# A change to a kernel

A Trainium2 kernel in Tile. Each change is traced through the code before it is run; then its result is given, and at the end why.

## The inputs

From the reference program:

~~~python
D_MODEL = 1024
BATCH = 1
SEQ = 256
DEPTH = 2
LRU_WIDTH = D_MODEL // 2
LRU_HEADS = 8
LRU_HEAD_DIM = LRU_WIDTH // LRU_HEADS
CONV_WIDTH = 4
LRU_C = 8.0
RWKV_WIDTH = D_MODEL // 2
RWKV_HEAD_DIM = 64
RWKV_HEADS = RWKV_WIDTH // RWKV_HEAD_DIM
DECAY_LORA = 64
AAA_LORA = 64
GATE_LORA = 128
RWKV_IN = 3 * RWKV_WIDTH + DECAY_LORA + AAA_LORA + GATE_LORA
EVEN_IN = 2 * LRU_WIDTH + RWKV_IN
GN_EPS = 64e-5
DIFF_HEAD_DIM = 64
DIFF_HEADS = D_MODEL // (2 * DIFF_HEAD_DIM)
DIFF_V_DIM = 2 * DIFF_HEAD_DIM
QKV_DIM = 2 * DIFF_HEADS * 2 * DIFF_HEAD_DIM + DIFF_HEADS * DIFF_V_DIM
ROPE_DIM = DIFF_HEAD_DIM // 4
ROPE_THETA = 500000.0
Q_BLOCK = 128
FFN_DIM = 2816
N_EXPERTS = 8
TOP_K = 2
EXPERT_DIM = 3584
RMS_EPS = 1e-6
kernel_name = 'hybrid_rglru_rwkv7_diffattn_moe'
F32 = jnp.float32
~~~

The reference program's inputs, by name, type and shape:

~~~text
x: float32 [1, 256, 1024]
positions: int32 [1, 256]
e_ln_mix: float32 [1, 1024]
e_w_in: float32 [1, 1024, 2816]
e_conv_w: float32 [1, 4, 512]
e_conv_b: float32 [1, 512]
e_gate_a_w: float32 [1, 8, 64, 64]
e_gate_a_b: float32 [1, 512]
e_gate_x_w: float32 [1, 8, 64, 64]
e_gate_x_b: float32 [1, 512]
e_lru_lambda: float32 [1, 512]
e_shift_mu: float32 [1, 1792]
e_w0: float32 [1, 512]
e_w2: float32 [1, 64, 512]
e_a0: float32 [1, 512]
e_a2: float32 [1, 64, 512]
e_g2: float32 [1, 128, 512]
e_k_k: float32 [1, 512]
e_k_a: float32 [1, 512]
e_r_k: float32 [1, 8, 64]
e_gn_w: float32 [1, 512]
e_gn_b: float32 [1, 512]
e_w_out: float32 [1, 1024, 1024]
e_ln_ffn: float32 [1, 1024]
e_ffn_gate: float32 [1, 1024, 2816]
e_ffn_up: float32 [1, 1024, 2816]
e_ffn_down: float32 [1, 2816, 1024]
o_ln_mix: float32 [1, 1024]
o_w_qkv: float32 [1, 1024, 3072]
o_q_norm: float32 [1, 64]
o_k_norm: float32 [1, 64]
o_lambda_q1: float32 [1, 64]
o_lambda_k1: float32 [1, 64]
o_lambda_q2: float32 [1, 64]
o_lambda_k2: float32 [1, 64]
o_subln: float32 [1, 128]
o_w_o: float32 [1, 1024, 1024]
o_ln_ffn: float32 [1, 1024]
o_router: float32 [1, 1024, 8]
o_moe_gate: float32 [1, 8, 1024, 3584]
o_moe_up: float32 [1, 8, 1024, 3584]
o_moe_down: float32 [1, 8, 3584, 1024]
~~~

## The kernel

This version passes the check below. Parts that the changes do not touch are left out, as marked.

~~~python
import itertools
import math
from contextlib import ExitStack
import numpy as np
import concourse.bass as bass
import concourse.bacc as bacc
import concourse.tile as tile
from concourse import mybir
from concourse.bass_utils import run_bass_kernel_spmd
F32 = mybir.dt.float32
F32R = mybir.dt.float32r
I32 = mybir.dt.int32
U8 = mybir.dt.uint8
AF = mybir.ActivationFunctionType
ALU = mybir.AluOpType
AX = mybir.AxisListType
PSUM = bass.MemoryType.PSUM
D = 1024
T = 256
NE = 8
FFN = 2816
ED = 3584
LAMBDA_INIT = 0.8 - 0.6 * math.exp(-0.3)
RMS_EPS = 1e-6
GN_EPS = 64e-5
C_DECAY = math.exp(-0.5)
NEG = -1.0e30
CAP = 96
CAPS = (96, 96, 96, 96, 96, 64, 64, 64)
BATCHES = ((0,), (5, 1), (2, 6), (3, 4), (7,))
UNITS = (256, 256, 256, 128)
NR3 = 3
PC = {}
_n = 0
for _name, _w in (("ln0", 8), ("ln1", 8), ("ln2", 8), ("ln3", 8), ("mu", 14), ("w0", 4), ("a0", 4), ("k_k", 4),
                  ("k_a", 4), ("r_k", 4), ("gn_w", 4), ("gn_b", 4), ("cw", 16), ("cb", 4),
                  ("ba", 4), ("bx", 4), ("lam", 4), ("qg", 1), ("kg", 1), ("sub", 1)):
    PC[_name] = (_n, _w)
    _n += _w
NPC = _n
CF = {"ident": (0, 128), "blk2": (128, 2), "iota8": (130, 8), "freq": (138, 8), "su": (146, 128),
      "ones": (274, 128), "blk": (402, 128), "iota": (530, 128), "caus": (658, 256), "id32": (914, 32)}
NCF = 946
NCF0 = 146
LEVELS = (1, 2, 4, 8, 16)
NCI = 256 + 32 * len(LEVELS)
def _shape_constants():
    p = np.arange(128)[:, None]
    j = np.arange(128)[None, :]
    cf = np.zeros((128, NCF), np.float32)
    def put(name, v):
        a, w = CF[name]
        cf[:, a:a + w] = v
    put("ident", p == j)
    put("su", p < j)
    put("ones", 1.0)
    put("blk", p // 64 == j // 64)
    put("blk2", p // 64 == np.arange(2)[None, :])
    put("iota8", np.arange(8)[None, :])
    freq = np.float32(500000.0) ** (-np.arange(0, 16, 2, dtype=np.float32) / np.float32(16))
    put("freq", freq[None, :])
    put("iota", j + 1)
    put("id32", p % 32 == np.arange(32)[None, :])
    caus = np.zeros((128, 256), np.float32)
    caus[:, 128:] = np.where(j <= p, 0.0, NEG)
    put("caus", caus)
    ci = np.zeros((128, NCI), np.int32)
    ci[:, 0:128] = p < j
    ci[:, 128:256] = p <= j
    r, j = p % 32, np.arange(32)[None, :]
# ... lines 71 to 77 stand in the diff
def body(tc, I, out, stop=None):
    nc = tc.nc
    V, S, G, PE = nc.vector, nc.scalar, nc.gpsimd, nc.tensor
    with ExitStack() as ctx:
        def pool(st, name, bufs, **k):
            return st.enter_context(tc.tile_pool(name=name, bufs=bufs, reuse_waits="tile", **k))
        consts = pool(ctx, "consts", 1)
        resid = pool(ctx, "resid", 1)
        raws = [(pool(ctx, "raw", 2), "raw")] * 2
        nraw = [0]
        xr = resid.tile([128, 2, D], F32, name="x")
        for t in range(2):
            nc.sync.dma_start(xr[:, t, :], I["x"][:, t, :])
        cf = consts.tile([128, NCF], F32, name="cf")
        pc = consts.tile([128, NPC], F32, name="pc")
        ci = consts.tile([128, NCI], U8, name="ci")
        nc.sync.dma_start(cf[:, :NCF0], I["cf"][:, :NCF0])
        def C(name):
            a, w = CF[name]
            return cf[:, a:a + w]
        def P(name, i=None):
            a, w = PC[name]
            return pc[:, a:a + w] if i is None else pc[:, a + i:a + i + 1]
        ident = C("ident")
        def split(hi, lo, src, E=V):
            S.activation(hi, src, AF.Copy)
            E.tensor_tensor(lo, src, hi.bitcast(F32), op=ALU.subtract)
        wps = [pool(ctx, "wp", 3)] * 3
        nw = [0]
        def load(src, n=2048):
            pl, tag = raws[nraw[0] % len(raws)]
            raw = pl.tile([128, 2048], F32, name="raw", tag=tag)
            nraw[0] += 1
            nc.sync.dma_start(raw[:, :n], src)
            return raw
        def hi_lo():
            pl = wps[nw[0] % len(wps)]
            nw[0] += 1
            w = pl.tile([128, 2, 1024], F32R, name="w")
            return w[:, 0], w[:, 1]
        def wsplit(raw, i):
            hi, lo = hi_lo()
            split(hi, lo, raw[:, i * 1024:(i + 1) * 1024])
            return hi, lo
        def wtile(src, parts, n=2048):
            raw = load(src, n)
            return [wsplit(raw, i) for i in range(parts)]
        class Stream:
            def __init__(self, srcs):
                self.srcs, self.raws, self.used = iter(srcs), [], 0
            def load_to(self, n):
                while len(self.raws) < n:
                    self.raws.append(load(next(self.srcs)))
            def next(self):
                self.used += 1
                self.load_to(self.used)
                return self.raws[self.used - 1]
        def mm(o, l, r, start=True, stop=True):
            PE.matmul(o, l, r, start=start, stop=stop, skip_group_check=True)
        def mm3(o, lh, rh, start, stop):
            mm(o, lh[0], rh[0], start, False)
            mm(o, lh[0], rh[1], False, False)
            mm(o, lh[1], rh[0], False, stop)
        def mm6(prods, start, stop):
            for n, (o, l, r) in enumerate(prods):
                mm(o, l[0], r[0], start and all(o is not q[0] for q in prods[:n]), False)
                mm(o, l[1], r[0], False, False)
            for n, (o, l, r) in enumerate(prods):
                mm(o, l[0], r[1], False, stop and all(o is not q[0] for q in prods[n + 1:]))
        def rsqrt_steps(pl, x, n, name):
            y = pl.tile([128, n], I32, name=name + "y")
            t = pl.tile([128, n], F32, name=name + "t")
            V.tensor_scalar(y, x.bitcast(I32), -0.5, 1597463007.0, op0=ALU.mult, op1=ALU.add)
            yf = y.bitcast(F32)
            for _ in range(3):
# ... lines 153 to 167 left out
        def x_part(hT, ps, tag, h, gain, ks=None):
            for k in (range(4 * h, 4 * h + 4, 2) if ks is None else ks):
                p = ps.tile([128, 2, T], F32, name=tag)
                for a in range(2):
                    for t in range(2):
                        PE.transpose(p[:, a, t * 128:(t + 1) * 128],
                                     xr[:, t, (k + a) * 128:(k + a + 1) * 128], ident)
                for a in range(2):
                    g = P(gain, k + a)
                    hi = hT[0][:, k + a, :]
                    if len(hT) == 1 and a == 1:
                        V.tensor_scalar(hi, p[:, a, :], g, None, op0=ALU.mult)
                        continue
                    S.activation(hi, p[:, a, :], AF.Copy, scale=g)
                    if len(hT) == 2:
                        V.scalar_tensor_tensor(hT[1][:, k + a, :], p[:, a, :], g, hi.bitcast(F32),
                                               op0=ALU.mult, op1=ALU.subtract)
# ... lines 185 to 195 left out
        def add_half(acc, h):
            w = slice(h * 512, (h + 1) * 512)
            for t in range(2):
                V.tensor_tensor(xr[:, t, w], acc[t], xr[:, t, w], op=ALU.add)
        def tok_steps(acc, aT, ks, wt, start, stop):
            for n, k in enumerate(ks):
                hi, lo = wt[n // 2]
                w = slice((n % 2) * 512, (n % 2 + 1) * 512)
                for t in range(2):
                    tt = slice(t * 128, (t + 1) * 128)
                    mm3(acc[t], (aT[0][:, k, tt], aT[1][:, k, tt]), (hi[:, w], lo[:, w]),
# ... lines 207 to 210 left out
        def run(g):
            for _ in g:
# ... lines 213 to 226 left out
        with ExitStack() as st:
            one = pool(st, "m_one", 1)
            psw = pool(st, "m_psw", 2, space=PSUM)
            pse = pool(st, "m_pse", 2, space=PSUM)
            psi = [pool(st, f"m_psi{i}", 1, space=PSUM) for i in range(2)]
            psc = pool(st, "m_psc", 2, space=PSUM)
# ... lines 233 to 247 left out
            for a in range(2):
                if a:
                    nc.sync.dma_start(pc, I["pc"])
                nc.sync.dma_start(raw0[:, a * 1024:(a + 1) * 1024], I["w_in"][0][:, a * 1024:(a + 1) * 1024])
            with tc.tile_pool(name="m_n", bufs=1) as tp:
# ... lines 253 to 267 left out
                p = psw.tile([128, 128], F32, name="pw")
                for _ in range(NWARM):
                    mm(p, ident, ident)
                n0, n1 = norm0(0), norm0(1)
                for _ in range(4):
                    next(n0)
                together(n0, n1)
                wt0 = [hi_lo() for _ in range(2)]
# ... lines 276 to 281 left out
                pk = [(psc if k % 2 else pse).tile([128, 2, T], F32, name="pc" if k % 2 else "pe") for k in range(4)]
# ... lines 283 to 306 left out
            def proj(i):
# ... lines 308 to 310 left out
                p = psw.tile([128, T], F32, name="pw")
# ... lines 312 to 320 left out
            lora = one.tile([128, 3, 512], F32, name="lora")
            nc.sync.dma_start(lora, I["lora"])
# ... lines 323 to 331 left out
            V.memset(cdec, -0.5 * C_DECAY)
            zero = one.tile([128, 128], F32, name="zero")
            V.memset(zero, 0.0)
            def shifted(dst, p, i):
                S.activation(dst, p, AF.Copy, scale=omu[:, i:i + 1])
                V.scalar_tensor_tensor(dst[:, 1:], p[:, :T - 1], P("mu", i), dst[:, 1:],
                                       op0=ALU.mult, op1=ALU.add)
            early = ExitStack()
            ab = pool(early, "m_ab", 1, side="right")
            ABs, Xs, R64s, Gs = [], [], [], []
            id32 = C("id32")
            for i in range(4):
                t_ = ab.tile([128, 2, 2, 2, 2, 128], F32, name=f"AB{i}")
                G.memset(t_, 0.0)
                ABs.append(t_)
                t_ = ab.tile([128, 4, 128], F32, name=f"G{i}")
                G.memset(t_, 0.0)
                Gs.append(t_)
            for i in range(2):
                t_ = ab.tile([128, len(LEVELS), 4, 32], F32, name=f"X{i}")
                for c in range(4):
                    G.tensor_copy(t_[:, :, c, :], id32[:, None, :].to_broadcast([128, len(LEVELS), 32]))
                Xs.append(t_)
                t_ = ab.tile([64, 4, 64], F32, name=f"R64{i}")
                G.memset(t_, 0.0)
                R64s.append(t_)
            G.tensor_tensor(s_, s_, y, op=ALU.mult)
            s2 = dcol(4)
            G.tensor_tensor(s2, s_, s_, op=ALU.mult)
            q_ = dcol(4)
            G.memset(q_, 1.0 / 17.0)
            for c in (15.0, 13.0, 11.0, 9.0, 7.0, 5.0, 3.0, 1.0):
                G.tensor_tensor(q_, q_, s2, op=ALU.mult)
                G.tensor_scalar(q_, q_, 1.0 / c, None, op0=ALU.add)
            G.tensor_tensor(q_, q_, s_, op=ALU.mult)
            sp4, nsp4 = dcol(4), dcol(4)
            G.tensor_scalar(sp4, q_, 2.0, None, op0=ALU.mult)
            G.tensor_tensor(sp4, sp4, y2, op=ALU.add)
            G.tensor_scalar(sp4, sp4, 4.0, None, op0=ALU.mult)
            G.tensor_scalar(nsp4, sp4, -1.0, None, op0=ALU.mult)
            wa = one.tile([128, T], F32, name="wa")
            xg = one.tile([128, T], F32, name="xg")
            def low_rank():
                p = [psw.tile([128, T], F32, name="pw") for _ in range(2)]
                for n, k in enumerate(K_ORDER):
                    w = slice(k * 128, (k + 1) * 128)
                    for i in range(2):
                        for part in range(2):
                            mm(p[i], wt0[i][0][:, w], hT[part][:, k, :], n == 0 and part == 0, False)
                    if n % 2:
                        yield
                for i in range(2):
                    for k in range(8):
                        mm(p[i], wt0[i][1][:, k * 128:(k + 1) * 128], hT[0][:, k, :], False, k == 7)
                    yield
                shifted(wa, p[0], 0)
                S.activation(wa[0:64], wa[0:64], AF.Tanh)
                shifted(xg, p[1], 1)
                S.activation(xg, xg, AF.Tanh, scale=0.5)
                V.tensor_scalar(xg, xg, 0.5, 0.5, op0=ALU.mult, op1=ALU.add)
            gw = one.tile([128, 2, 4, 128], F32, name="gw")
            yT = (one.tile([128, 8, T], F32R, name="yThi"), one.tile([128, 8, T], F32R, name="yTlo"))
            osb = one.tile([128, 2, 8, 64], F32, name="osb")
            mask = ci[:, 0:256][:, None, :].to_broadcast([128, 2, 256])
            st_ = [{} for _ in range(4)]
            def elem(hp):
                d = st_[hp]
                cs = slice(hp * 128, (hp + 1) * 128)
                k0 = wk.tile([128, T], F32, name="k0")
                shifted(k0, (yield from proj(2 + 3 * hp)), 6 + hp)
                r0 = wk.tile([128, T], F32, name="r0")
                shifted(r0, (yield from proj(3 + 3 * hp)), 2 + hp)
# ... lines 404 to 411 stand in the diff
                S.activation(ta, pd[:, 1, :], AF.Tanh, bias=a0h[:, hp:hp + 1], scale=0.5)
                S.activation(w, w, AF.Exp, bias=cdec, scale=-0.5 * C_DECAY)
                yield
                Wc = wk.tile([128, 2, 129], F32, name="Wc", bufs=1)
                Wi = wk.tile([128, 2, 128], F32, name="Wi", bufs=1)
                mid = wk.tile([128, 3], F32, name="mid", bufs=4)
                for t in range(2):
                    V.tensor_tensor_scan(Wi[:, t, :], w[:, t * 128:(t + 1) * 128], zero, 1.0,
                                         op0=ALU.mult, op1=ALU.add)
                V.tensor_copy(mid[:, 0:2], Wi[:, :, 63])
                V.reciprocal(Wc[:, :, 0], mid[:, 0:2])
                for t in range(2):
                    S.activation(Wc[:, t, 1:], Wi[:, t, :], AF.Copy, scale=Wc[:, t, 0:1])
                V.tensor_tensor(mid[:, 2:3], Wc[:, 0, 128:129], mid[:, 1:2], op=ALU.mult)
                V.reciprocal(Wi, Wc[:, :, 1:])
                sq = wk.tile([128, T], F32, name="tmp")
                S.activation(sq, k0, AF.Square, scale=P("k_k", hp))
                pn = pse.tile([128, 2, T], F32, name="pe")
                for t in range(2):
                    mm(pn[:, 0, 2 * t:2 * t + 2], sq[:, t * 128:(t + 1) * 128], C("blk2"))
                yield
                kss = wk.tile([128, 4], F32, name="kss")
                V.tensor_scalar(kss, pn[:, 0, 0:4], 1e-24, None, op0=ALU.max)
# ... lines 435 to 440 stand in the diff
                       rnb[:, 2 * t:2 * t + 2, :].rearrange("p a b -> p (a b)"), ident)
                kk = wk.tile([128, 2, 128], F32, name="kk", bufs=1)
                V.scalar_tensor_tensor(kk.rearrange("p a b -> p (a b)"), k0, P("k_k", hp), pn[:, 0, :],
                                       op0=ALU.mult, op1=ALU.mult)
                yield
                ar = wk.tile([128, 2, 2, 128], F32, name="ar", bufs=4)
                V.scalar_tensor_tensor(ar[:, 0], kk, -1.0, Wc[:, :, 0:128], op0=ALU.mult, op1=ALU.mult)
                V.tensor_tensor(ar[:, 1], r0.rearrange("p (a b) -> p a b", a=2), Wc[:, :, 1:], op=ALU.mult)
                bw = wk.tile([128, 2, 128], F32, name="bw")
                ta3 = ta.rearrange("p (a b) -> p a b", a=2)
                V.scalar_tensor_tensor(bw, ta3, 1.0, kk, op0=ALU.add, op1=ALU.mult)
                V.scalar_tensor_tensor(bw, bw, 0.5, Wi, op0=ALU.mult, op1=ALU.mult)
                tk = wk.tile([128, T], F32, name="tmp")
                S.activation(tk, ta, AF.Identity, scale=kah[:, hp:hp + 1], bias=okah[:, hp:hp + 1])
                V.tensor_tensor(k0, k0, tk, op=ALU.mult)
                kw = wk.tile([128, 2, 128], F32, name="kw")
                V.tensor_tensor(kw, k0.rearrange("p (a b) -> p a b", a=2), Wi, op=ALU.mult)
                yield
                qb = wk.tile([128, T], F32, name="tmp")
                V.scalar_tensor_tensor(qb, r0, P("r_k", hp), k0, op0=ALU.mult, op1=ALU.mult)
                pb = pse.tile([128, 2, T], F32, name="pe")
                mm(pb[:, 0, :], C("blk"), qb)
                b_ = one.tile([128, T], F32, name=f"bon{hp}")
                V.tensor_tensor(b_, pb[:, 0, :], v0, op=ALU.mult)
                yield
                d.update(v0=v0, bw=bw, kw=kw, ar=ar, mid=mid, bon=b_)
            def ptile(hp):
                return psi[hp % 2].tile([128, 4, 128], F32, name="pi")
            def ctile():
                return psc.tile([128, 4, 128], F32, name="pc")
            def scores(hp):
                d = st_[hp]
                bw, kw, ar, v0 = d["bw"], d["kw"], d["ar"], d["v0"]
                AB = ABs[hp]
                for l, lhs in enumerate((bw, kw)):
                    pas = [ctile() for _ in range(2)]
                    for t in range(2):
                        for h in range(2):
                            hs = slice(h * 64, (h + 1) * 64)
                            mm(pas[h][:, 2 * t:2 * t + 2, :], lhs[hs, t, :], ar[hs, :, t, :])
                    for h in range(2):
                        V.copy_predicated(AB[:, l, h].rearrange("p t a j -> p t (a j)"), mask,
                                          pas[h].rearrange("p (t a) j -> p t (a j)", t=2))
                    yield
                pt = ctile()
                for n, a in enumerate((v0[:, 0:128], v0[:, 128:256], bw[:, 0, :], kw[:, 0, :])):
                    PE.transpose(pt[:, n, :], a, ident)
                tok = ab.tile([128, 4, 128], F32, name="tok", bufs=4)
                S.activation(tok, pt, AF.Copy)
                d["tok"] = tok
                yield
            def inverse(hp):
                q = hp % 2
                R64, Gt = R64s[q], Gs[hp]
                nl = len(LEVELS)
                def blk(i, n=32):
                    return slice(i * n, (i + 1) * n)
                def AT(c, rows, cols):
                    return ABs[hp][rows, 0, c // 2, c % 2, 0, cols]
                def blocks_mm(lhs, rhs):
                    p = ptile(hp)
                    for c in range(4):
                        for i in range(4):
                            mm(p[blk(i), c, 0:32], lhs(c, blk(i)), rhs(c, blk(i)))
                    return p[:, :, 0:32]
                R = None
                for n in range(nl):
                    Xp = blocks_mm(lambda c, b: AT(c, b, b), lambda c, b: id32[b] if n == 0 else R[b, c, :])
                    om = ci[:, 256 + 32 * n:288 + 32 * n][:, None, :].to_broadcast([128, 4, 32])
                    X = Xs[q][:, n]
                    V.copy_predicated(X, om, Xp)
                    yield
# ... lines 513 to 595 left out
                                 AF.Copy)
                    yield
            def gnorm(hp):
                o4 = osb[:, :, 2 * hp:2 * hp + 4, :]
                st8 = wk.tile([128, 2, 2, 4], F32, name="gst")
                mu_, va_ = st8[:, 0], st8[:, 1]
                V.tensor_reduce(mu_, o4, axis=AX.X, op=ALU.add)
                V.tensor_scalar(mu_, mu_, 1.0 / 64, None, op0=ALU.mult)
                o2 = wk.tile([128, 2, 4, 64], F32, name="o2", bufs=1)
                V.tensor_tensor(o4, o4, mu_[:, :, :, None].to_broadcast([128, 2, 4, 64]), op=ALU.subtract)
                S.activation(o2, o4, AF.Square)
                V.tensor_reduce(va_, o2, axis=AX.X, op=ALU.add)
                V.tensor_scalar(va_, va_, 1.0 / 64, GN_EPS, op0=ALU.mult, op1=ALU.add)
                rs = rsqrt(wk, va_.rearrange("p a b -> p (a b)"), 8, "gn")
                V.tensor_tensor(o4, o4, rs.rearrange("p (a b) -> p a b", a=2)[:, :, :, None]
                                .to_broadcast([128, 2, 4, 64]), op=ALU.mult)
                pg = pse.tile([128, 2, T], F32, name="pe")
                for q in range(2):
                    for t in range(2):
                        PE.transpose(pg[:, q, t * 128:(t + 1) * 128],
                                     o4[:, t, 2 * q:2 * q + 2, :].rearrange("p a b -> p (a b)"), ident)
                pu = pse.tile([128, 2, T], F32, name="pe")
                for q in range(2):
                    mm(pu[:, q, :], lora[:, 2, (hp + q) * 128:(hp + q + 1) * 128], xg)
                for q in range(2):
                    hq = hp + q
                    y_ = wk.tile([128, T], F32, name="tmp")
                    S.activation(y_, pg[:, q, :], AF.Identity, scale=P("gn_w", hq), bias=P("gn_b", hq))
                    V.tensor_tensor(y_, y_, st_[hq]["bon"], op=ALU.add)
                    V.tensor_tensor(y_, y_, pu[:, q, :], op=ALU.mult)
                    split(yT[0][:, 4 + hq, :], yT[1][:, 4 + hq, :], y_)
            hv_ = one.tile([128, 4, T], F32, name="hv")
            def lru(j):
                xc = wk.tile([128, T], F32, name="xc", bufs=1)
                tav = wk.tile([128, T], F32, name="tav", bufs=1)
                txv = wk.tile([128, T], F32, name="txv", bufs=1)
                av = wk.tile([128, T], F32, name="av", bufs=1)
                p = yield from proj(14 + j)
                S.activation(xc, p, AF.Identity, scale=P("cw", 12 + j), bias=P("cb", j))
                for s in range(1, 4):
                    V.scalar_tensor_tensor(xc[:, s:], p[:, :T - s], P("cw", 4 * (3 - s) + j), xc[:, s:],
                                           op0=ALU.mult, op1=ALU.add)
                yield
                pgt = psw.tile([128, 2, T], F32, name="pw")
                for g in range(2):
                    mm(pgt[:, g, :], gw[:, g, j, :], xc)
                S.activation(tav, pgt[:, 0, :], AF.Tanh, scale=0.5, bias=bah[:, j:j + 1])
                S.activation(txv, pgt[:, 1, :], AF.Tanh, scale=0.5, bias=bxh[:, j:j + 1])
                S.activation(av, tav, AF.Exp, scale=nsp4[:, j:j + 1], bias=nsp4[:, j:j + 1])
                S.activation(tav, tav, AF.Tanh, scale=sp4[:, j:j + 1], bias=sp4[:, j:j + 1])
                a2 = wk.tile([128, T], F32, name="tmp2")
                V.tensor_tensor(a2, av, av, op=ALU.mult)
                V.scalar_tensor_tensor(tav, a2, 1.0, tav, op0=ALU.add, op1=ALU.mult)
                V.scalar_tensor_tensor(xc, txv, 1.0, xc, op0=ALU.add, op1=ALU.mult)
                yield
                S.activation(tav, tav, AF.Sqrt)
                V.scalar_tensor_tensor(xc, xc, 0.5, tav, op0=ALU.mult, op1=ALU.mult)
                V.tensor_tensor_scan(hv_[:, j, :], av, xc, 0.0, op0=ALU.mult, op1=ALU.add)
                yield
            def lru_gate(*js):
              for j in js:
                p = yield from proj(18 + j)
                g2 = wk.tile([128, T], F32, name="tmp2")
                S.activation(g2, p, AF.Square)
                V.tensor_scalar(g2, g2, 0.044715, 1.0, op0=ALU.mult, op1=ALU.add)
                V.tensor_tensor(g2, g2, p, op=ALU.mult)
                S.activation(g2, g2, AF.Tanh, scale=math.sqrt(2.0 / math.pi))
                V.scalar_tensor_tensor(g2, g2, 1.0, p, op0=ALU.add, op1=ALU.mult)
                V.scalar_tensor_tensor(g2, g2, 0.5, hv_[:, j, :], op0=ALU.mult, op1=ALU.mult)
                split(yT[0][:, j, :], yT[1][:, j, :], g2)
                yield
            hT1 = new_hT()
# ... lines 668 to 678 stand in the diff
                yield from low_rank()
                wt1.append(wsplit(raw1, 1))
                for hp in range(4):
                    yield from elem(hp)
                    yield from scores(hp)
                    if hp == 0:
                        nc.sync.dma_start(gw, I["gates"])
            def tail(g, name):
                yield from g
            def norm_of(hp):
                gnorm(hp)
                yield
            over = set()
            todo = {"h": (heads(), ())}
            for hp in range(4):
                todo["abcd"[hp]] = tail(inverse(hp), f"i{hp}"), (f"h{hp}",) + ((f"i{hp - 2}",) if hp > 1 else ())
                todo["0123"[hp]] = tail(chain(hp), f"c{hp}"), (f"i{hp}",)
            todo["n"] = norm_of(0), ("c0", "c1")
            todo["f"] = seq(lru(0), lru(1), lru(2), lru(3)), ("h0",)
            todo["g"] = lru_gate(0, 1, 2, 3), ("l0",)
            todo["o"] = out_half(0), ("g3",)
            used = []
            def step(n):
                g, need = todo[n]
                if n == "g" and min(used.count("g") // 4, 3) > used.count("f") // 6 - 1:
                    return False
                if not over.issuperset(need):
                    return False
                if next(g, todo) is todo:
                    del todo[n]
# ... lines 709 to 716 stand in the diff
                    over.add("l0")
                elif n == "g" and cnt == 16:
                    over.add("g3")
                elif n in "0123" and cnt == 7:
                    over.add("c" + n)
                return True
            late_ = []
            for n in PLAN:
                late_.append(n)
                k = 0
                while k < len(late_):
                    m = late_[k]
                    if m not in todo:
                        late_.pop(k)
                    elif m not in late_[:k] and step(m):
                        late_.pop(k)
                        k = 0
                    else:
                        k += 1
            while any(n not in "fgo" for n in todo):
                for n in list(todo):
                    if n in todo:
                        step(n)
            early.close()
            raws = raws + [(pool(ctx, "raw2", 5, side="right"), "raw")] * 5
            wps = wps + [pool(ctx, "wp2", 1, side="right")]
            nraw[0] = nw[0] = 0
            gnorm(2)
            used.append("N")
            for n in "fgo":
                while n in todo:
                    step(n)
            run(out_half(1))
            pass
            hT = hT1
        if stop == "mix":
            return dump()
        ranks = [0] * NE
        def expert_weights():
            def rows(m, r, u):
                per = 8 if m == "m_gu" else 4
                e = ranks[r]
                for i in range(per * u, per * u + (per if UNITS[u] == 256 else per // 2)):
                    yield I[m][e, i] if isinstance(e, int) else I[m][bass.ds(e, 1), i].rearrange("e p n -> (e p) n")
            last = None
            for r in itertools.chain(*BATCHES):
                for u in range(len(UNITS)):
                    yield from rows("m_gu", r, u)
                    if last:
                        yield from rows("m_down", *last)
                    last = r, u
            yield from rows("m_down", *last)
        rout = pool(ctx, "rout", 1)
        raw5 = pool(ctx, "raw5", 2)
        mid_st = ctx.enter_context(ExitStack())
        tabp = pool(mid_st, "tabp", 1)
        def tables():
            rows = tabp.tile([128, 5, 64], F32, name="rows")
            nc.scalar.dma_start(rows, I["rows"].broadcast_to([128, 5, 64]))
            posi = tabp.tile([128, 2], I32, name="posi")
            nc.scalar.dma_start(posi, I["pos"])
            posf = tabp.tile([128, 2], F32, name="posf")
            V.tensor_copy(posf, posi)
            ang = tabp.tile([128, 2, 8], F32, name="ang")
            for t in range(2):
                V.tensor_scalar(ang[:, t, :], C("freq"), posf[:, t:t + 1], None, op0=ALU.mult)
            rk = tabp.tile([128, 2, 8], F32, name="rk")
            MAGIC = 12582912.0
            V.tensor_scalar(rk, ang, 1.0 / (2 * math.pi), MAGIC, op0=ALU.mult, op1=ALU.add)
            V.tensor_scalar(rk, rk, MAGIC, None, op0=ALU.subtract)
            c1 = 6.28125
            c2 = float(np.float32(np.round((2 * math.pi - c1) * 2 ** 21) / 2 ** 21))
# ... lines 789 to 839 left out
        with ExitStack() as st:
# ... lines 841 to 862 left out
            def down(acc, h, c):
# ... lines 864 to 867 left out
                tok_mm(acc, fT, range(4 * c, min(4 * c + 4, 22)), wt, c == 0, c == 5)
            acc = [psa.tile([128, 512], F32, name=f"acc{t}") for t in range(2)]
            for j in range(11):
# ... lines 871 to 881 left out
                if j >= 2 and j % 2 == 0:
                    down(acc, 0, j // 2 - 1)
            hT = new_hT()
            ss2 = ssp.tile([128, 2, 2], F32, name="ss")
            for h in range(2):
                if h == 1:
                    acc = [psa.tile([128, 512], F32, name=f"acc{t}") for t in range(2)]
                for c in range(0 if h else 5, 6):
                    down(acc, h, c)
                add_half(acc, h)
                x_part(hT, pst, "pt", h, "ln2")
# ... lines 893 to 895 left out
        with ExitStack() as st:
# ... lines 897 to 908 left out
            def qkv(j):
                pq = [psq.tile([128, 512], F32, name="pq") for _ in range(2)]
# ... lines 911 to 967 left out
            def soft(h):
# ... lines 969 to 971 left out
                ps_ = [pss.tile([128, 384], F32, name="pt") for _ in range(2)]
                for t in range(2):
                    for c in range(2):
                        cs = slice(c * 64, (c + 1) * 64)
                        mm(ps_[c][:, cols[t]], qT[0][cs, h, t * 128:(t + 1) * 128], qT[1][cs, h, :128 * (t + 1)])
# ... lines 977 to 1032 left out
            acc = [[None, None], [None, None]]
            def w_o(h, wt, kh, t, b0=0):
                tt = slice(t * 128, (t + 1) * 128)
                for b, (hi, lo) in enumerate(wt, b0):
                    k = 4 * kh + 2 * b
                    mm6([(acc[h][t], (oT[0][:, k + i, tt], oT[1][:, k + i, tt]),
                          (hi[:, i * 512:(i + 1) * 512], lo[:, i * 512:(i + 1) * 512])) for i in range(2)],
                        k == 0, k == 6)
            def added(h, t):
                w = slice(h * 512, (h + 1) * 512)
                V.tensor_tensor(xr[:, t, w], acc[h][t], xr[:, t, w], op=ALU.add)
# ... lines 1044 to 1076 left out
            def warm(n):
                p = ps.tile([128, 512], F32, name="pa")
                for _ in range(n):
                    mm(p, cr[:, 0, :], oT[0][:, 0:2, :])
            def stagger(gens):
# ... lines 1082 to 1086 left out
                for g in live:
                    for _ in g:
                        pass
            d0, d1 = {}, {}
            def first_out():
                for h in range(2):
                    acc[h] = [psq.tile([128, 512], F32, name="pq") for _ in range(2)]
# ... lines 1094 to 1104 left out
                todo2["wxyz"[n]] = [weigh(2 * n), [str(2 * n), str(2 * n + 1), "vV"[n // 2]] + (["wxyz"[n - 2]] if n > 1 else [])]
            length = dict(q=20, k=7, Q=20, K=7, v=10, V=10, o=4)
            length.update({c: 3 for c in "01234567wxyz"})
            count2 = {c: 0 for c in length}
            used2 = []
            def step2(c):
                if any(count2[x] < length[x] for x in todo2[c][1]):
                    return False
                next(todo2[c][0])
                count2[c] += 1
                used2.append(c)
                return True
            late_ = []
            for c in PLAN2:
                late_.append(c)
                k = 0
                while k < len(late_):
                    m = late_[k]
                    if count2[m] == length[m]:
                        late_.pop(k)
                    elif m not in late_[:k] and step2(m):
                        late_.pop(k)
                        k = 0
                    else:
                        k += 1
            while any(count2[c] < length[c] for c in length):
                for c in length:
                    if count2[c] < length[c]:
                        step2(c)
            for g, _ in todo2.values():
                assert next(g, g) is g
            pass
            rT = one.tile([128, 8, T], F32, name="rT", tag="qT0")
            ss3 = ssp.tile([128, 2, 2], F32, name="ss")
            pp = pso.tile([128, 3, NE], F32, name="po")
            wt = [wtile(I["w_o"][2 * h + 1], 2) for h in range(2)]
            ms = ExitStack()
            ms.enter_context(tc.manual_schedule())
            a_ = nraw[0] % len(raws)
            raws = [(raw5, "raw")] * 2 + raws[a_:] + raws[:a_] + [(hTp, "hThi"), (hTp, "hTlo")]
            nraw[0] = 0
            W = Stream(expert_weights())
            W.load_to(11)
            pl = [None, None]
            w_o(0, wt[0], 1, 0)
            added(0, 0)
            S.activation(ge[:, 0, :], xr[:, 0, 0:2], AF.Silu)
            pl[0] = psq.tile([128, 512], F32, name="pq")
            w_o(1, wt[1], 1, 0)
            turned(0, 0)
            squared(0, 0)
            added(1, 0)
            w_o(0, wt[0], 1, 1)
            turned(1, 0)
            squared(1, 0)
            logits(0, 0)
            added(0, 1)
            pl[1] = psq.tile([128, 512], F32, name="pq")
            w_o(1, wt[1][:1], 1, 1)
            logits(1, 0)
            turned(0, 1)
            first = top2(0)
            for _ in range(5):
                next(first)
            squared(0, 1)
            w_o(1, wt[1][1:], 1, 1, 1)
            added(1, 1)
            logits(0, 1)
            turned(1, 1)
            squared(1, 1)
            run(first)
# ... lines 1176 to 1189 stand in the diff
        mid_st.close()
        with ExitStack() as st:
            wk = pool(st, "e_wk", 2)
            raws = raws + [(wps[0], "w")] * 3 + [(wps[3], "w")] + [(pool(st, "raw3", NR3), "raw")] * NR3
            psg = pool(st, "e_psg", 1, space=PSUM)
            psd = pool(st, "e_psd", 1, space=PSUM)
            ps = pool(st, "e_ps", 3, space=PSUM)
            xa = wk.tile([128, 2, D], F32, name="xa", bufs=1)
            ln3 = P("ln3")
            def ranking():
                V.scalar_tensor_tensor(key, slot[:, 2, :], 8.0, C("iota8"), op0=ALU.mult, op1=ALU.subtract)
                V.memset(key[:, 0:1], 1.0e6)
                V.max(key8, key)
                V.max_index(rank, key8, key)
                V.tensor_copy(key8, rank)
                V.tensor_tensor(perm, key8[:, :, None].to_broadcast([128, NE, NE]),
                                C("iota8")[:, None, :].to_broadcast([128, NE, NE]), op=ALU.is_equal)
                ordered(slot2, slot, 3)
            def read_ranks():
                for r in range(1, NE):
                    ranks[r] = nc.values_load(rank[0:1, r:r + 1].bitcast(I32), engines=[mybir.EngineType.SP],
                                              min_val=0, max_val=NE - 1)
            def ordered(dst, src, n):
                V.tensor_tensor(pjk[:, :n], src[:, :, None, :].to_broadcast([128, n, NE, NE]),
                                perm[:, None, :, :].to_broadcast([128, n, NE, NE]), op=ALU.mult)
                V.tensor_reduce(dst, pjk[:, :n], axis=AX.X, op=ALU.add)
            def onehot(batch, caps, base):
                n = sum(caps)
                oh = wk.tile([128, 2, 2 * CAP], F32, name="oh", bufs=2)
                ohs = wk.tile([128, 2, 2 * CAP], F32, name="ohs", bufs=1)
                for t in range(2):
                    o = 0
                    for r, cap in zip(batch, caps):
                        sl = (slot2 if ranked else slot)[:, t, r:r + 1]
                        iot = C("iota")[:, :cap]
                        if base is not None:
                            V.tensor_scalar(oh[:, t, o:o + cap], iot, float(base + CAPS[r]), sl, op0=ALU.add,
                                            op1=ALU.is_equal)
                        else:
                            V.tensor_scalar(oh[:, t, o:o + cap], iot, sl, None, op0=ALU.is_equal)
                        o += cap
                    V.tensor_scalar(ohs[:, t, :n], oh[:, t, :n], rs3[:, t:t + 1], None, op0=ALU.mult)
                return oh, ohs
            def gather(xg, ohs, k, n):
                p = ps.tile([128, 2, 2 * CAP], F32, name="pt")
                for i in range(2):
                    for t in range(2):
                        mm(p[:, i, :n], xr[:, t, (k + i) * 128:(k + i + 1) * 128], ohs[:, t, :n], t == 0, t == 1)
                S.activation(xg[:, k, :n], p[:, 0, :n], AF.Copy, scale=ln3[:, k:k + 1])
                V.tensor_scalar(xg[:, k + 1, :n], p[:, 1, :n], ln3[:, k + 1:k + 2], None, op0=ALU.mult)
            def back(oT, oh, caps):
                p = ps.tile([128, 2, 2, 128], F32, name="pt")
                o = 0
                for a, cap in enumerate(caps):
                    for t in range(2):
                        PE.transpose(p[:cap, a, t, :], oh[:, t, o:o + cap], ident)
                    S.activation(oT[:cap, a], p[:cap, a], AF.Copy)
                    if cap == 64:
                        V.tensor_copy(oT[64:128, a], p[:64, a])
                    o += cap
            def hidden(W, G, n, xs):
                p = psg.tile([128, 3, 512], F32, name="gu")
                per = 256 // n
                for k in range(8):
                    if k % per == 0:
                        w = W.next()
                    for g in range(G):
                        for c in range(4):
                            o = (k % per * 4 + c) * 2 * n
                            mm(p[32 * c:32 * c + 32, g, :2 * n], xs(k, g), w[:, o:o + 2 * n], k == 0, k == 7)
                sg = wk.tile([128, 3, 256], F32, name="sg", bufs=1)
                S.activation(sg[:, :G, :n], p[:, :G, :n], AF.Silu)
# ... lines 1262 to 1294 left out
            def give_back(r, a, dn, G, oT, fresh, done):
# ... lines 1296 to 1298 left out
                for h in range(2):
# ... lines 1300 to 1307 left out
                    for p0, np_, c0, wd, src in parts:
                        cs = slice(c0, c0 + wd)
                        split(yh[p0:p0 + np_, cs], yl[p0:p0 + np_, cs], src)
# ... lines 1311 to 1400 left out
            cnt = nc.values_load(cint[0:1, 0:1], min_val=0, max_val=T + CAP)
            with tc.If(cnt > CAP):
                for over in (0, CAP):
                    experts(over, Stream(expert_weights()))
def _pack(inputs):
# ... lines 1406 to 1424 left out
    tiles = [w[:, 2560:2688], w[:, 2688:2816]]
# ... lines 1426 to 1460 left out
    put("ln1", cols(f["e_ln_ffn"][0]))
# ... lines 1462 to 1473 left out
    A["pc"] = pcv
    lora = np.zeros((128, 3, 512), np.float32)
    lora[0:64, 0] = f["e_w2"][0]
    lora[64:128, 1] = f["e_a2"][0]
    lora[:, 2] = f["e_g2"][0]
    A["lora"] = lora
# ... lines 1480 to 1495 left out
    I = {k: nc.dram_tensor(k, v.shape, mybir.dt.from_np(v.dtype), kind="ExternalInput").ap() for k, v in A.items()}
# ... lines 1497 to 1501 left out
~~~

## The check

Each version is built for the chip and then run in the instruction-level simulator with its race detector on. The run must end, and the outputs must be finite and agree with the reference within bounds. A version can fail by a data race, a semaphore race, a deadlock, NaN or inf, wrong values, a read of memory that it has not written, or a refusal by the build. The simulator fills memory that was never written with NaN and refuses most reads of bytes that still belong to an earlier tile. Tile gives a tile its slot at its first write; tiles of one tag take their slots in the order in which the code first writes them, while other ready work may be reordered; a deadlock over slots is found when the kernel is built. The race detector takes semaphore waits and drains, with what follows from them, as order. Queue order serves between TensorE's matmuls and transposes, except in the row-tile case below; on another engine it does not order a compute instruction's write after an earlier compute instruction's read, whatever the distance. It also counts as data races, when nothing orders them, two engines on one PSUM bank and 32-partition quadrant, reads included; two matmuls from different row tiles of one tiling mode into one bank and quadrant; and two Pool instructions in which different Q7 cores both read or both write the same 16 partitions, the cores being counted from each operand's start partition. A wait on an engine's compute instruction covers its earlier compute instructions. Most reads of SBUF or PSUM bytes last written under another tensor's name are refused, padding included.

## Change 1, to the kernel above

~~~diff
--- before.py
+++ after.py
@@ -71,7 +71,7 @@
     for n, b in enumerate(LEVELS):
         ci[:, 256 + 32 * n:288 + 32 * n] = (r // (2 * b) == j // (2 * b)) & (r % (2 * b) >= b) & (j % (2 * b) < b)
     return cf, ci
-PLAN = "hhhhhhhhhhhhhhhhhhhhhhhhaahhhhhhaahaahhaaahhhhahhhbbbahhabhhhhhhbhaa0hb0h0h0hhhhfbhcbbfhfbfb0fhfcfhfchhhhb0ffffhhchbcb1111hcfcc1fgchhfffchf1hhccgcgg1hdgdf0ddddggfddgdfc2222gg2dd22ddd333ggff333f3ggggooooonoooN"
+PLAN = "hhhhhhhhhhhhhhhhhhhhhhhhhaahhhhhhaahaahhaaahhhhhahhhbbbahhabhhhhhhbhaa0hb0h0hh0hhhhfbhcbbfhfbfb0fhfcfhfchhhhb0ffffhhchbcb1111hcfcc1fgchffhhfchf1hhccgcgg1hdgdf0ddddggfddgdfc2222gg2dd22ddd333ggff333f3ggggooooonoooN"
 PLAN2 = "qqqqqqqqqQQQkkkQQqkqkqqQQ0QQQ0QQqQ1QQQQ1QK0v22QqqkKqqqqQk13KvKv2vvvVKK3vv4w45K3vV654VwyyxyozoV75V6vwVxV67VV7xVzozo"
 K_ORDER = (0, 2, 1, 3, 4, 6, 5, 7)
 NWARM = 8
@@ -404,8 +404,8 @@
                 v0 = wk.tile([128, T], F32, name="v0")
                 shifted(v0, (yield from proj(4 + 3 * hp)), 10 + hp)
                 pd = pse.tile([128, 2, T], F32, name="pe")
-                mm(pd[:, 0, :], lora[:, 0, cs], wa)
-                mm(pd[:, 1, :], lora[:, 1, cs], wa)
+                mm(pd[:, 0, :], lora[0:64, 0, cs], wa[0:64])
+                mm(pd[:, 1, :], lora[64:128, 1, cs], wa[64:128])
                 ta = wk.tile([128, T], F32, name="ta", bufs=1)
                 w = wk.tile([128, T], F32, name="tmp")
                 S.activation(w, pd[:, 0, :], AF.Tanh, bias=w0h[:, hp:hp + 1], scale=0.5)
@@ -435,6 +435,7 @@
                 rn = rsqrt(wk, kss, 4, "kn")
                 rnb = wk.tile([128, 4, 64], F32, name="rnb", bufs=1)
                 S.activation(rnb, rn[:, :, None].to_broadcast([128, 4, 64]), AF.Copy)
+                yield
                 pn = pse.tile([128, 2, T], F32, name="pe")
                 for t in range(2):
                     mm(pn[:, 0, t * 128:(t + 1) * 128],
@@ -668,11 +669,15 @@
             ss1 = ssp.tile([128, 2, 2], F32, name="ss")
             def out_half(kh):
                 for h in range(2):
-                    acc = [psw.tile([128, 512], F32, name="pw") for _ in range(2)]
+                    pl_, tag = (psc, "pc") if h else (psw, "pw")
+                    acc = [pl_.tile([128, 512], F32, name=tag) for _ in range(2)]
                     yield from tok_steps(acc, yT, range(4 * kh, 4 * kh + 4), wtile(I["w_out"][2 * h + kh], 2), True, True)
+                    if kh == 1 and h == 1:
+                        x_part(hT1, pse, "pe", 0, "ln1")
                     add_half(acc, h)
                     if kh == 1:
-                        x_part(hT1, pse, "pe", h, "ln1")
+                        if h == 1:
+                            x_part(hT1, pse, "pe", 1, "ln1")
                         sq_part(ss1, h, wk.tile([128, 512], F32, name="o2", bufs=1))
             ch = [chain(hp) for hp in range(4)]
             def heads():
@@ -709,8 +714,8 @@
                     return True
                 used.append(n)
                 cnt = used.count(n)
-                if n == "h" and cnt in (23, 40, 57, 74):
-                    over.add(f"h{cnt // 17 - 1}")
+                if n == "h" and cnt in (24, 42, 60, 78):
+                    over.add(f"h{cnt // 18 - 1}")
                 elif n in "abcd" and cnt == 14:
                     over.add(f"i{'abcd'.index(n)}")
                 elif n == "f" and cnt == 6:
@@ -1176,14 +1181,14 @@
             norm = rstd_steps(ssp, ss3, "rs")
             warm(2)
             logits(1, 1)
-            warm(2)
+            warm(4)
             second = top2(1)
             for _ in range(5):
                 next(second)
                 next(norm)
             rs3 = result_of(norm)
             run(second)
-            warm(2)
+            warm(6)
         if stop == "attn":
             ms.close()
             return dump()
~~~

### Trace

1. The hunks, in the diff's order.
- Hunk 1: `PLAN` gains `h` letters and moves some `f`. It touches only the order in which Python traces the generators.
- Hunk 2: the two low-rank matmuls into `pd` (pool `pse`, tag `pe`, [128, 2, 256] fp32) shrink from 128 contraction rows to `lora[0:64, 0, cs]` with `wa[0:64]` and `lora[64:128, 1, cs]` with `wa[64:128]`.
- Hunk 3: a `yield` is added in `elem`, between the write of `rnb` and the second `pn` tile.
- Hunk 4: in `out_half`, `acc` for h = 1 comes from `psc`, tag `pc`. For kh = 1, `x_part(..., 0, "ln1")` moves to trip h = 1, ahead of `add_half(acc, 1)`.
- Hunk 5: the marks for `h0` to `h3` move from counts 23, 40, 57, 74 to 24, 42, 60, 78, with divisor 18.
- Hunk 6: two `warm` calls grow from 2 to 4 and from 2 to 6 matmuls into a tile of tag `pa`.

2. Hunk 2, values. `_pack` sets `lora = np.zeros(...)`, `lora[0:64, 0] = f["e_w2"][0]` and `lora[64:128, 1] = f["e_a2"][0]`. The dropped rows were zeros, so both products keep their values. `wa` is written on all 128 partitions by `shifted(wa, p[0], 0)`, and `lora` by one full DMA, so both halves are written under their own names before the first read.

3. Hunk 2, legality. In the first matmul both operands start at partition 0; in the second both start at partition 64. The Trainium skill, TensorE: Matmul & The Clock Gate, states that the row position of the tile must match the start partition of the operands, at 0, 32, 64 or 96. Both comply. The outputs cover 128 partitions and 256 fp32 columns, inside one bank. The build has no ground for refusal here.

4. Hunk 2, banks. `pd` holds 2 × 256 × 4 = 2048 bytes per partition, exactly one bank. `pd[:, 0, :]` is bytes 0 to 1023 and `pd[:, 1, :]` is bytes 1024 to 2047 of that bank. With `cs` 128 columns wide, each matmul writes partitions 0 to 127, all four quadrants. For hp = 0, `cs` is 0:128; for hp = 3 it is 384:512; the layout is the same on every trip.

5. Hunk 2, row tiles. Before the change both matmuls used all 128 rows, one tile, and queue order served. Now the first runs on array rows 0 to 63 and the second on rows 64 to 127, both 64 rows by 128 columns: two row tiles of one tiling mode. The Trainium skill, PSUM — Partial Sum Buffer, states that different row tiles must not access one bank at the same time, that software has to synchronise them, and that disjoint columns of the bank do not avoid a collision. Does anything order these two?
- The lines `mm(pd[:, 0, :], ...)` and `mm(pd[:, 1, :], ...)` are adjacent, with no `yield`, drain or other instruction between them.
- The second does not read anything derived from the first. Its inputs `lora` and `wa[64:128]` are complete earlier, written by the DMA and by `shifted`.
- The first reader of `pd`, `S.activation(w, pd[:, 0, :], AF.Tanh, ...)`, comes after both in the code, so no reader stands between them to carry a wait.
- Two TensorE instructions on one tile get queue order only, and the check does not accept queue order across row tiles of one tiling mode in one bank and quadrant.

The passing code shows the contrasting layout: `scores` takes `pas = [ctile() for _ in range(2)]` and sends rows `hs` of head h to `pas[h]`, a bank for each row tile, and `soft` does likewise with `ps_[c]`. `pd` has no such split. The pair is a bank conflict on all four quadrants, met in `elem(0)`.

6. Hunks 3 and 5, counts. Each head gains one yield, so the stride goes from 17 to 18. The old first mark 23 is 6 + 17; the 6 is `low_rank`, with 4 yields from `if n % 2` over 8 trips and 2 from the second loop. The new marks are 6 + 18, 6 + 36, 6 + 54, 6 + 72 = 24, 42, 60, 78. The names: 24 // 18 − 1 = 0, 42 // 18 − 1 = 1, 60 // 18 − 1 = 2, 78 // 18 − 1 = 3. Marks and yields agree. A cross-check: `elem` has 6 old yields of its own, `scores` 3, leaving 8 for three `proj` calls, which does not divide by 3. One further yield of `elem` cannot be placed in the printed lines either, and the yields of `proj` are left out; with unequal `proj` lengths the base changes, but the added yield still shifts mark k by k + 1, which is exactly 23→24, 40→42, 57→60, 74→78.

7. Hunk 3, the new gap. At the new `yield`, the first `pn` has been read by `V.tensor_scalar(kss, ...)`, so no `pe` slot is held unread. `rnb` (`bufs=1`) is written only in `elem`, which runs serially. `rn` comes from `rsqrt(wk, kss, 4, "kn")`, a name distinct from `"gn"`, and is already consumed by the copy into `rnb`. Other generators stepping in here cannot take these slots.

8. Hunk 1. `step` refuses a generator whose `need` is not in `over`, and the `while` loops drain what `PLAN` leaves. The new `PLAN` opens with 25 `h`, past the mark 24, before the first `a`. The bodies of `inverse` and `chain` that the new interleaving crosses are partly left out.

9. Hunk 4, slots. [128, 512] fp32 is 2048 bytes, the same as `ctile`'s [128, 4, 128], so tag `pc` does not grow. Both `pc` slots are held across the yields of `tok_steps` in trip h = 1 of `out_half(0)`. If `chain` takes `ctile()` in that window, it needs a slot freed by `add_half`, traced later, and a slot deadlock becomes possible. In `PLAN` the `o` steps follow the last `3`, and `gnorm` uses `pse`. The lines of `chain` and the yields of `tok_steps` are left out, so this stays open as a possibility only.

10. Hunk 4, the moved read. For kh = 1: h = 0 runs `add_half(acc, 0)` on `xr` columns 0:512. In h = 1, `x_part(..., 0, ...)` transposes k = 0 to 3, columns 0:512, already final; `add_half(acc, 1)` writes 512:1024; `x_part(..., 1, ...)` then reads k = 4 to 7. Every slice of `hT1` is still written once, from final data.

11. Hunk 6. The extra matmuls repeat `mm(p, cr[:, 0, :], oT[0][:, 0:2, :])` with start and stop set, from one row tile into one tile whose handle stays local to `warm`. Queue order covers them and nothing reads the result.

12. Weighing. The conflict of step 5 rests on printed lines, holds on every schedule and arises in the first `elem`. The slot deadlock of step 9 would surface earlier, at build, but it is only possible and `PLAN` argues against it. The forecast is a data race on the `pd` bank between the two 64-row matmuls.

Verdict before the run: it fails with a data race (chance of passing: 7 in 100).

### Result

The version failed with a data race.

~~~text
PsumBankConflict: PSUM bank conflict (core 0): PE WRITE(pe_453) and the earlier PE WRITE(pe_453) both use PSUM bank 2, partitions 0-31, and nothing orders them: the earlier instruction is PE instruction #145 and engine PE is only synchronized with PE instructions through #96. PSUM collision: two Tensor Engine matmuls from different row tiles (stationary operands at SBUF partitions 0 and 64, tiling mode 64x128) write the same PSUM bank quadrant (partitions 0-127 and 0-127) without ordering. The PE array runs different row tiles of one tiling mode concurrently; on trn2 this is NRT error 1004 (PSUM_COLLISION) at 4 or more fp32 columns per matmul and silently wrong sums at 1-2 columns.
Prior Instruction I-454 :  PE Matmult wait:S[DMAHW7_49]>=16 out=[dt.float32@pe_453_set:[[512, 128], [1, 256]]] in=[dt.float32@wa_291_set:[[256, 64], [1, 256]], dt.float32@lora_214_set:[[1536, 64], [1, 128]]] start_tensor_calc=True stop_tensor_calc=True tile_size=(64, 128) tile_position=(0, 0) 
Current Instruction I-455 :  PE Matmult out=[dt.float32@pe_453_set+256:[[512, 128], [1, 256]]] in=[dt.float32@wa_291_set+16384:[[256, 64], [1, 256]], dt.float32@lora_214_set+98816:[[1536, 64], [1, 128]]] start_tensor_calc=True stop_tensor_calc=True tile_size=(64, 128) tile_position=(64, 0)  update:S[PE_49]+=2
~~~

## Trying a fix

Step 5 found it: pe_453 is the tile `pd`, I-454 is the product at tile_position (0, 0), and I-455 is the one at (64, 0), writing 256 elements further along bank 2. Each product needs a bank of its own, and tag `pe` has two.

~~~diff
--- before.py
+++ after.py
@@ -404,11 +404,11 @@
                 v0 = wk.tile([128, T], F32, name="v0")
                 shifted(v0, (yield from proj(4 + 3 * hp)), 10 + hp)
-                pd = pse.tile([128, 2, T], F32, name="pe")
-                mm(pd[:, 0, :], lora[0:64, 0, cs], wa[0:64])
-                mm(pd[:, 1, :], lora[64:128, 1, cs], wa[64:128])
+                pd = [pse.tile([128, T], F32, name="pe") for _ in range(2)]
+                mm(pd[0], lora[0:64, 0, cs], wa[0:64])
+                mm(pd[1], lora[64:128, 1, cs], wa[64:128])
                 ta = wk.tile([128, T], F32, name="ta", bufs=1)
                 w = wk.tile([128, T], F32, name="tmp")
-                S.activation(w, pd[:, 0, :], AF.Tanh, bias=w0h[:, hp:hp + 1], scale=0.5)
-                S.activation(ta, pd[:, 1, :], AF.Tanh, bias=a0h[:, hp:hp + 1], scale=0.5)
+                S.activation(w, pd[0], AF.Tanh, bias=w0h[:, hp:hp + 1], scale=0.5)
+                S.activation(ta, pd[1], AF.Tanh, bias=a0h[:, hp:hp + 1], scale=0.5)
                 S.activation(w, w, AF.Exp, bias=cdec, scale=-0.5 * C_DECAY)
                 yield
~~~

Two live `pe` tiles lie in two banks, so the row tiles no longer meet. PSUM stays at 8 banks: 2 each for `psw`, `pse` and `psc`, and 1 for each of two `psi` pools. Both slots are now taken at once, but both readers follow without a `yield`, and the printed users of `pe` finish their reads before yielding. The remaining risk is a second fault in `out_half` or the new `PLAN`, through left-out lines of `chain`. Chance of passing: 87 in 100.

The patched version passed the check.

The run confirms that two `pe` tiles cure the fault with both half-row products kept; it was not run on a chip. `pd` now takes both `pse` slots, so the next `pe` tile has no spare one. "the printed users of `pe` finish their reads before yielding" is false: the first `pn` is read by `V.tensor_scalar(kss, ...)` after a `yield`.

## Why change 1 failed

The rule: matmuls from different row tiles of one tiling mode must not write one bank and quadrant without a wait or a drain that orders them; queue order does not count. The message states it, and the Trainium skill, PSUM — Partial Sum Buffer, agrees. In the original kernel both products used all 128 rows, so there were no separate row tiles and queue order served. The fault is real on a chip too: that page records error 1004 at 4 or more fp32 columns per matmul, and these write 256.

The trace in hindsight. The forecast before the first run was right, and step 5 decided it.

Step 6 is false in its cross-check: "`elem` has 6 old yields of its own" and "leaving 8 for three `proj` calls, which does not divide by 3". `elem` had 5 and `scores` 3, leaving 17 − 8 = 9, which fits three per `proj`; `lru` likewise has 3 of its own, and 3 + 3 = 6 is its mark. So "One further yield of `elem` cannot be placed in the printed lines either" has no ground. The marks 24, 42, 60, 78 were right.

Steps 8 and 9 rested on left-out lines (`inverse`, `chain`, `tok_steps`). The slot deadlock of step 9 is settled: the patched version keeps `acc` in `psc`, the new `PLAN` and the added `yield`, and it builds and passes.

To carry over. When a change trims a matmul's contraction to a partition slice such as 0:64 or 64:128, check whether a neighbouring matmul of the same tile size from the other slice writes the same PSUM bank and quadrant. Disjoint columns and queue order do not separate the two; a PSUM tile in a bank of its own for each slice does, and so does a wait or a drain between the two matmuls.
